# A change to a kernel

A Trainium2 kernel in raw Bass for eight cores. Each change is traced through the code before it is run; then its result is given, and at the end why.

## The inputs

From the reference program:

~~~python
D_MODEL = 2048
BATCH = 2
SEQ = 4096
DEPTH = 1
HEAD_DIM = 128
HEADS_PER_GROUP = 8
DILATED_GROUPS = ((128, 1), (512, 4), (2048, 16))
N_ATTN_GROUPS = len(DILATED_GROUPS)
ATTN_QKV = N_ATTN_GROUPS * HEADS_PER_GROUP * HEAD_DIM
ATTN_OUT = HEADS_PER_GROUP * HEAD_DIM
BLK = 128
ROPE_THETA = 500000.0
ROT_DIM = HEAD_DIM // 4
POOL_SIZES = (2, 4, 8, 16)
POOL_WIDTH = D_MODEL // 2
POOL_GROUP = POOL_WIDTH // len(POOL_SIZES)
IN_COLS = 3 * ATTN_QKV + ATTN_OUT + 2 * POOL_WIDTH + 2 * D_MODEL
NORM_EPS = 1e-6
kernel_name = "hybrid_dilated_attn_pool_gated_merge"
def setup_inputs(seed: int = 0) -> dict:
    key = jax.random.key(seed)
    ks = jax.random.split(key, 12)
    f = jnp.float32
    x = jax.random.normal(ks[0], (BATCH, SEQ, D_MODEL), f)
    norm_gain = 1.0 + 0.02 * jax.random.normal(ks[1], (D_MODEL,), f)
    w_in = jax.random.normal(ks[2], (D_MODEL, IN_COLS), f) * D_MODEL ** -0.5
    b_gates = 0.02 * jax.random.normal(ks[3], (2 * D_MODEL,), f)
    q_norm_gain = 1.0 + 0.02 * jax.random.normal(ks[4], (HEAD_DIM,), f)
    k_norm_gain = 1.0 + 0.02 * jax.random.normal(ks[5], (HEAD_DIM,), f)
    pool_maps = jax.random.normal(ks[6], (len(POOL_SIZES), POOL_GROUP, POOL_GROUP), f) * POOL_GROUP ** -0.5
    pool_scale = 1.0 + 0.1 * jax.random.normal(ks[7], (POOL_WIDTH,), f)
    w_branch_attn = jax.random.normal(ks[8], (ATTN_OUT, D_MODEL), f) * ATTN_OUT ** -0.5
    w_branch_pool = jax.random.normal(ks[9], (POOL_WIDTH, D_MODEL), f) * POOL_WIDTH ** -0.5
    w_out = jax.random.normal(ks[10], (D_MODEL, D_MODEL), f) * D_MODEL ** -0.5
    return {"x": x, "norm_gain": norm_gain, "w_in": w_in, "b_gates": b_gates,
            "q_norm_gain": q_norm_gain, "k_norm_gain": k_norm_gain,
            "pool_maps": pool_maps, "pool_scale": pool_scale,
            "w_branch_attn": w_branch_attn, "w_branch_pool": w_branch_pool, "w_out": w_out}
~~~

## The kernel

This version passes the check below. Parts that the changes do not touch are left out, as marked.

~~~python
from collections import defaultdict, namedtuple
from contextlib import ExitStack
import numpy as np
import ml_dtypes
import concourse.bass as bass
import concourse.mybir as mybir
from concourse.bass_utils import run_bass_kernel_spmd
F32 = mybir.dt.float32
BF16 = mybir.dt.bfloat16
AF = mybir.ActivationFunctionType
ALU = mybir.AluOpType
D = 2048
KC = 16
W0 = 512
SEQ = 4096
EPS = 1e-6
NHEAD = 8
SQ128 = float(np.sqrt(128.0))
BQ, BK, BV, BZA, BU, BZP, BG = 0, 24, 48, 72, 80, 88, 96
C_QG, C_KG, C_PS, C_BG, C_IC, C_GN, C_QH, C_KH = 0, 1, 2, 10, 42, 106, 122, 123
NCST = 124
# ... lines 22 to 33 left out
WROW = {k: i for i, k in enumerate(weight_rows())}
# ... lines 35 to 40 left out
NVST, NKST = 7, 5
FIRST = 4
class Kind:
    def __init__(self, name, n, late, hl, halo, own, stat):
        self.name, self.n, self.late, self.hl = name, n, late, hl
        self.own = own
        self.halo = []
# ... lines 48 to 51 left out
        assert r in (0, 16)
        self.nh = len(self.halo)
# ... lines 54 to 63 left out
def _masks(kd):
# ... lines 65 to 76 left out
    if kd.late:
        halo = ((k < kd.hl) & (k >= kd.hl + m - 128)).astype(np.float32)
# ... lines 79 to 92 left out
KINDS = [
# ... lines 94 to 113 left out
NOUT = max(kd.n for kd in KINDS)
XCOLS = max(kd.xcols for kd in KINDS)
NTB = max(kd.ntab for kd in KINDS)
NMSK = 512 * max(len(kd.masks) for kd in KINDS)
# ... lines 118 to 124 left out
class Common:
    def __init__(self, nc):
# ... lines 127 to 129 left out
        self.cst, o = self.put(nc, "cst", o, [128, NCST + 4], F32)
# ... lines 131 to 136 left out
        halo = [kd for kd in KINDS if kd.nh]
# ... lines 138 to 151 left out
        for i in range(8):
            t, o = self.put(nc, f"xs{i}", o, [128, 2 * W0], F32)
# ... lines 154 to 157 left out
def layout(nc, kd, com):
    n_, LATE, HL, NH = kd.n, kd.late, kd.hl, kd.nh
    base, limit = com.base, com.limit
    M = Bag()
    up = up32
    def one(name, off, shape, dt):
        n = int(np.prod(shape[1:])) * (2 if dt == BF16 else 4)
        assert off % 32 == 0 and off + n <= limit, (kd.name, name, off, n, limit)
        return nc.alloc_sbuf_tensor_at("s_" + kd.name + name, shape, dt, offset=base + off), up(off + n)
    def many(name, k, off, shape, dt):
        ts = []
        for i in range(k):
            t, off = one(f"{name}{i}", off, shape, dt)
            ts.append(t)
        return ts, off
    o = com.end
    M.sq, o = many("sq", 2, o, [128, 512], BF16)
    M.rr, o = many("rr", 2, o, [128, 512], F32)
    HW = 16 + n_
    o_hO = o
    M.hO, o = one("hO", o, [128, KC, HW], BF16)
    o_hL = o_hend = o
    if LATE:
        M.hL, o = one("hL", o, [128, KC, 16, LATE // 16], BF16)
    OW = com.ow
    M.w = list(com.w)
    if NH:
        t, o = many("w", 12, OW + 4096 * FIRST, [128, KC, 128], BF16)
        X = OW + 8 * 4096
    else:
        t, o = many("wl", 2, o_hend, [128, KC, 128], BF16)
        assert o <= OW
        r, o = many("w", 2, OW + 4096 * FIRST, [128, KC, 128], BF16)
        t, X = t + r, o
    M.w += t
    M.xs = list(com.xs)
    M.hR, M.acc = com.hR, com.acc
    M.sqf = [com.sqf]
    if NH:
        M.kst, o = many("kst", NKST, o, [128, 512], BF16)
        M.vst, o = many("vst", kd.nvst, o, [128, 768 if HL < 128 else 512], BF16)
        assert o + halo_rooms(kd)[1] <= com.o_hR
        offs = [0, o, o + up(2 * KC * kd.size[1]), com.o_hR, o]
        M.hT = [com.hR[:, :, 0:kd.size[0]]]
        M.hT += [one(f"hT{c}", offs[c], [128, KC, kd.size[c]], BF16)[0] for c in range(1, NH)]
        x1, off = many("xt", 8, o_hO, [128, 2 * kd.size[1]], F32)
        M.xs += x1
        M.rsb0, off = one("rsb_0", off, [128, W0], F32)
        M.erow, off = one("erow", off, [1, W0], BF16)
# ... lines 207 to 220 stand in the diff
    M.ez, o = many("ez", 2, o, [128, 512], F32)
    o_pT = X
    M.E, o = many("E", 4, o, [128, 512], BF16)
    M.Es, o = many("Es", 2, o, [128, 256], BF16)
    M.S16, o = one("S16", o, [128, n_], BF16)
    def early(o):
        M.o_msk = o
        M.msk, o = one("msk", o, [128, 512 * len(kd.masks)], BF16)
        M.o_vT = o
        M.vT, o = many("vT", 2, o, [128, VTW], BF16)
        M.tabb, o = one("tabb", o, [128, 2, kd.ntab], BF16)
        M.rotb, o = one("rotb", o, [128, kd.nx], BF16)
        M.qS, o = many("qS", 4, o, [128, n_], BF16)
        return o
    kS, vS = [None] * 3, [None] * 3
    M.kS, M.vS = kS, vS
    def keys0(o):
        kS[0], o = many("kS0", 2, o, [128, K0W], BF16)
        return o
    def values0(o):
        vS[0], o = many("v0", 2, o, [128, NV0, 128], BF16)
        return o
    def keys1(o):
        kS[1], o = many("kS1", 2, o, [128, K1W], BF16)
        return o
    def values1(o):
        vS[1], o = many("v1", 2, o, [128, 4 * NV1, 128], BF16)
        return o
    def group2(o):
        kS[2], o = many("k2", 2, o, [128, K2W], BF16)
        vS[2], o = many("v2", 2, o, [128, NV2, 128], BF16)
# ... lines 252 to 264 left out
    M.aT, o = one("aT", o, [128, NHEAD, n_], BF16)
    if NH:
        need = 1024 * len(kd.masks) + 4 * VTW + 4 * kd.ntab + 2 * kd.nx + 8 * n_ + 4 * K0W + 64
        o_top = (limit - need) // 32 * 32
        assert o_top >= max(o, com.o_hR + 16384), (kd.name, o_top, o)
        o = keys0(early(o_top))
    o_end2 = o
    if not NH:
        x1, off = many("xt", 3, X, [128, 2 * kd.size[1]], F32)
        M.xs += x1
        t, off = one("sqfy", off, [128, 2 * W0], F32)
        M.sqf.append(t)
        M.rsb0, off = one("rsb_0", off, [128, W0], F32)
        M.rsb, off = many("rsb", 2, off, [128, W0], F32)
        M.erow, off = one("erow", off, [1, W0], BF16)
        assert off <= M.o_msk
    UW = M.UW = 16 + n_
    M.dT, o_d = one("dT", o_dT, [128, 8, n_], BF16)
    assert o_d + 64 <= (o_aT if NH else o_k2)
    M.u0, o = many("u0", 2, o_hL if LATE else M.o_vT, [128, UW], F32)
    M.ue, o = many("ue", 1, o, [128, UW], F32)
    assert not LATE or o <= OW
    t, o = one("ue1", M.o_vT if LATE else o, [128, UW], F32)
    M.ue.append(t)
    M.pm, o_tz = one("pmw", o, [128, KC * 128], BF16)
    M.pT, o = one("pT", o_pT, [128, 8, n_], BF16)
    M.mT, o = one("mT", o, [128, KC, n_], BF16)
    assert o <= o_dT
    M.dfix, _ = one("dfix", o_d, [128, 16], F32)
    M.xr, o = many("xr", 4, o_dT, [128, 512], F32)
    M.ob, o = many("ob", 3, o, [128, 512], F32)
# ... lines 296 to 302 stand in the diff
    out, order = [], []
    def weight(key):
        order.append(key)
        return len(order) - 1
    def span(back):
        return ([(-back, back)] if back else []) + kd.own
    if kd.nh:
        v = [weight(("b", BV + 16 + h)) for h in range(NHEAD)]
        k = [weight(("b", BK + 16 + h)) for h in range(NHEAD)]
        for cs in ([0], [1], [2], [3], [4])[0:kd.nh]:
            for what, ws in (("v", v), ("k", k)):
                for h in range(NHEAD):
                    for c in cs:
                        out.append((what, h, 2, c, 0, kd.size[c], ws[h]))
    for h in range(NHEAD):
        units = []
        for g in range(3):
            back = (128, 512, 0)[g] if kd.late else 0
            for what, blk in (("K", BK), ("V", BV), ("Q", BQ)):
                sp = kd.own if what == "Q" else span(back)
                units.append((what, g, ("b", blk + 8 * g + h), sp))
        units.append(("Z", 0, ("b", BZA + h), kd.own))
        if not kd.nh and h == 0:
# ... lines 326 to 328 left out
            for m in range(len(kd.own)):
                for (what, g, _, sp), w in zip(first, ws):
                    out.append((what, h, g, m, *sp[m], w))
        for what, g, key, sp in units:
            w = weight(key)
            for m, (a, n) in enumerate(sp):
                out.append((what, h, g, m, a, n, w))
    for b in range(8):
        w = weight(("b", BU + b))
        for m, (a, n) in enumerate(cut(0, 16 + kd.n)):
            out.append(("U", b, 0, m, a, n, w))
    for b in range(8):
        w = weight(("b", BZP + b))
        for m, (a, n) in enumerate(kd.own):
            out.append(("P", b, 0, m, a, n, w))
    for b in range(KC):
        for g in range(2):
            w = weight(("b", BG + 16 * g + b))
            for m, (a, n) in enumerate(kd.own):
                out.append(("G", b, g, m, a, n, w))
        w = weight(("y", b))
        for m, (a, n) in enumerate(kd.own):
            for g in range(2):
                out.append(("Y", b, g, m, a, n, w))
    for b in range(16):
        w = weight(("o", b))
        for m, (a, n) in enumerate(kd.own):
            out.append(("O", b, 0, m, a, n, w))
    return out, order
def jobs_of(kd, g, M):
    n_, NH, HL = kd.n, kd.nh, kd.hl
    C16 = n_ // 16
    hb = 1 if kd.late else 0
    out = []
    def pair(kb, vb, qa, qall, qb, mask):
        n0, n1 = qa[1], qb[1]
        mm = [(kb[0], qa[0], 0, n0), (kb[2], qb[0], n0, n1), (kb[1], qall, 256, n0 + n1)]
        pv = [(vb[1], 256, 0, n0 + n1, True, False), (vb[0], 0, 0, n0, False, n1 == 0), (vb[2], n0, n0, n1, False, True)]
        return dict(nq=n0 + n1, mask=mask, halves=2, mm=[x for x in mm if x[3]], pv=[x for x in pv if x[3]])
# ... lines 368 to 374 stand in the diff
            n0, n1 = kr(b), max(kr(b + 1), 0)
            p = b - 1 if b + hb else b
            jobs.append(pair([kb(p), kb(b), kb(b + 1)], [vb(p), vb(b), vb(b + 1)], (q(128 * b, n0), n0),
                             q(128 * b, n0 + n1), (q(128 * b + 128, n1), n1), "full" if b + hb else "cut"))
            jobs[-1]["sum"] = (lambda t, b=b, w=n0 + n1: t[:, 128 * b:128 * b + w]), (lambda t, w=n0 + n1: t[:, 0:w])
        for j in range(0, len(jobs), 2):
            js = jobs[j:j + 2]
            w = sum(x["nq"] for x in js)
            out.append((js, lambda t, j=j, w=w: t[:, 256 * j:256 * j + w], lambda t, w=w: t[:, 0:w]))
    elif g == 1:
# ... lines 385 to 391 stand in the diff
        for r in range(4):
            p = -1 if hb else 0
            jobs.append(pair([kb(r, p), kb(r, 0), kb(r, 1)], [vb(r, p), vb(r, 0), vb(r, 1)], (q(L * r, 128), 128),
                             q(L * r, 128 + n1), (q(L * r + 128, n1), n1), "full" if hb else "cut"))
            jobs[-1]["sum"] = (lambda t, r=r, w=128 + n1: t[:, r:4 * w:4]), (lambda t, w=128 + n1: t[:, 0:w])
        w = 128 + n1
        for J in range(2):
            out.append((jobs[2 * J:2 * J + 2],
                        lambda t, J=J, w=w: t[:, 0:4 * w].rearrange("p (l r) -> p r l", r=4)[:, 2 * J:2 * J + 2],
                        lambda t, w=w: t[:, 0:2 * w].rearrange("p (r l) -> p r l", r=2)))
        if L > 256:
            e = L - 256
            mm, pv = [], []
            for r in range(4):
                mm += [(kb(r, 1), q(L * r + 256, e), e * r, e), (kb(r, 2), q(L * r + 256, e), 256 + e * r, e)]
                pv += [(vb(r, 1), e * r, e * r, e, True, False), (vb(r, 2), 256 + e * r, e * r, e, False, True)]
            dv = lambda t, e=e: t[:, 1024:1024 + 4 * e].rearrange("p (l r) -> p r l", r=4)
            sv = lambda t, e=e: t[:, 0:4 * e].rearrange("p (r l) -> p r l", r=4)
# ... lines 410 to 416 stand in the diff
            for pq in range(2):
                r = 2 * bi + pq
                c = 2 * C16 * pq
                for b in range(2):
# ... lines 421 to 427 stand in the diff
            part = (lambda t, bi=bi: t[:].rearrange("p (l b r) -> p r b l", r=8, b=2)[:, 2 * bi:2 * bi + 2],
                    lambda t: t[:, 0:4 * C16].rearrange("p (r b l) -> p r b l", r=2, b=2))
            jobs.append(dict(nq=4 * C16, mask="mix", halves=2, mm=mm, pv=pv, sum=part))
        w = 8 * C16
        for J in range(2):
            out.append((jobs[2 * J:2 * J + 2],
                        lambda t, J=J: t[:].rearrange("p (l b r) -> p r b l", r=8, b=2)[:, 4 * J:4 * J + 4],
                        lambda t, w=w: t[:, 0:w].rearrange("p (r b l) -> p r b l", r=4, b=2)))
# ... lines 436 to 442 stand in the diff
            dv = lambda t, r0=r0, k=k: t[:].rearrange("p (l r) -> p r l", r=16)[:, r0:r0 + k]
            sv = lambda t, k=k: t[:, 0:C16 * k].rearrange("p (r l) -> p r l", r=k)
            part = (lambda t, dv=dv: dv(t)[0:C16]), (lambda t, sv=sv: sv(t)[0:C16])
            out.append(([dict(nq=C16 * k, mask="own", halves=1, mm=mm, pv=pv, sum=part)], dv, sv))
    return out
Job = namedtuple("Job", "u no job c0 grp first last dv sv")
class Plan:
    def __init__(self, kd, M):
        self.kd, self.M = kd, M
        raw, self.worder = stream(kd)
        nown = len(kd.own)
        self.NP = len(raw)
        self.ns1 = sum(r[0] in "vk" for r in raw)
        self.nfirst = self.ns1 if kd.nh else 7 * nown
        self.raw = {s for s, r in enumerate(raw[0:self.nfirst]) if r[3] == 0}
        self.last = {}
        begin = {}
        for s, (what, i, g, m, a, n, w) in enumerate(raw):
            if what in "KVQ":
                self.last[(what, 3 * i + g)] = s
                begin.setdefault(3 * i + g, s)
        self.u_begin = begin
        s3 = self.s3 = next(s for s, r in enumerate(raw) if r[0] == "U")
# ... lines 466 to 468 left out
        for u in range(24):
            first = 3
            if not kd.nh and u < 3:
# ... lines 472 to 484 left out
        assert [self.qk_at[s] for s in sorted(self.qk_at)] == list(range(len(self.jobs)))
# ... lines 486 to 579 left out
        self.scn = {}
# ... lines 581 to 591 left out
        self.gno = {(self.pieces[q].i, self.pieces[q].g, self.pieces[q].m): i for i, q in enumerate(self.gat)}
# ... lines 593 to 598 left out
    def xpos(self, c, j):
        if self.kd.nh:
# ... lines 601 to 605 left out
class Sems:
    def __init__(self, nc, es):
        def sem(name):
            return es.enter_context(nc.semaphore("s_" + name))
        def ring(name, k):
            return [sem(f"{name}{i}") for i in range(k)]
        self.x, self.w = ring("x_landed", 16), ring("w_landed", 16)
        self.cst, self.msk, self.tab, self.pm = sem("cst_landed"), sem("msk_landed"), ring("tab_landed", 2), sem("pm_landed")
        self.ks, self.vs = ring("k_spilled", NKST), ring("v_spilled", NVST)
        self.lk, self.lv = ring("halo_k_landed", 2), ring("halo_v_landed", 2)
        self.tv = [ring(f"v{g}_turned", 2) for g in range(3)]
        self.xr, self.ob = ring("xr_landed", 4), ring("out_written", 3)
        self.ones, self.con, self.clr, self.vz = sem("ones_set"), sem("consts_made"), sem("pads_cleared"), sem("vst_cleared")
        self.ga, self.gd = sem("gain_act"), sem("gain_dve")
        self.sqx, self.acc, self.stat = sem("x_squared"), sem("x_summed"), sem("x_sum_spread")
        self.rsl, self.rs, self.sc, self.late, self.halo = (
            sem("rms_log"), sem("rms_made"), sem("x_scaled"), sem("late_copied"), sem("pool_halo_set"))
        self.mm, self.hs, self.qk, self.pv, self.mp = (
            sem("projected"), sem("head_summed"), sem("scored"), sem("weighted"), sem("mapped"))
        self.bank = ring("bank_empty", 8)
# ... lines 626 to 631 stand in the diff
    NH, nown = kd.nh, len(kd.own)
    have_w, have_x = set(), set()
    def x_ready(c, kc):
        if (c, kc) not in have_x:
            have_x.add((c, kc))
            t.wait_ge(s.sc, P.scn[(c, kc)])
    def raw_ready(kc):
        if ("raw", kc) not in have_x:
            have_x.add(("raw", kc))
# ... lines 641 to 665 left out
            t.matmul(ps[b][:, 0:n], lhsT=M.ones[:], rhs=sq, start=True, stop=True).then_inc(s.hs, 1)
    def scores(j):
        J = P.jobs[j]
        h, g = J.u // 3, J.u % 3
        b, use = P.qk[j]
        if use:
            t.wait_ge(s.bank[b], use)
        need = max(P.ropes[("K", J.u)], P.ropes[("Q", J.u)])
        if g == 2 and NH:
# ... lines 675 to 684 stand in the diff
        J = P.jobs[j]
        h, g = J.u // 3, J.u % 3
        E = M.E[j % 4]
        if J.first:
            b, use = P.nu[J.grp]
            if use:
                t.wait_ge(s.bank[b], use)
        t.wait_ge(s.tv[g][h % 2], 16 * (h // 2 + 1))
        if g == 2 and NH:
            t.wait_ge(s.lv[h % 2], 16 * (h // 2 + 1))
        t.wait_ge(s.mk, j + 1)
        pv = J.job["pv"]
        for k, (vap, e1, cc, n, st, sp) in enumerate(pv):
            v = vap(M.vS[g][h % 2])
            ins = t.matmul(ps[P.nu[J.grp][0]][:, J.c0 + cc:J.c0 + cc + n], lhsT=v, rhs=E[0:v.shape[0], e1:e1 + n], start=st, stop=sp)
            if k == len(pv) - 1:
                ins.then_inc(s.pv, 1)
    def den_sum(h, m):
        b, use = P.de[(h, m)]
        a, n = kd.own[m]
# ... lines 705 to 707 left out
    def pool_map(q):
        p = P.pieces[q]
        b, use = P.map[q]
        t0, n = kd.own[p.m]
# ... lines 712 to 725 left out
    def ready(q):
# ... lines 727 to 732 left out
        if p.what == "U" and p.a == 0 and p.i == 0:
            t.wait_ge(s.halo, 1)
# ... lines 735 to 740 left out
        if p.what == "O" and p.i == 0:
            t.wait_ge(s.mT, nown * (KC - 1) + p.m + 1)
        if p.a < 0 and "late" not in have_x:
            have_x.add("late")
            t.wait_ge(s.late, 16 + 4 * (NH - 1))
    def project(q, kc):
# ... lines 747 to 753 left out
        elif p.what in "vk":
            x_ready(p.m, kc)
            rhs = M.hT[p.m][:, kc, :]
        elif p.what in "KVQZ":
# ... lines 758 to 766 left out
        elif p.what in "PG":
# ... lines 768 to 773 left out
        ins = t.matmul(ps[p.bank][:, 0:n], lhsT=lhs, rhs=rhs, start=kc == 0, stop=kc == steps - 1)
        if kc == steps - 1:
            ins.then_inc(s.mm, 1)
# ... lines 777 to 816 left out
def act_program(e, K):
    kd, M, P, s, ps = K.kd, K.M, K.P, K.s, K.ps
    NH, nown, n_ = kd.nh, len(kd.own), kd.n
    late = kd.late
# ... lines 821 to 834 left out
    def rms(c):
# ... lines 836 to 839 left out
        if c > 2:
            e.wait_ge(s.sc, P.scn[(c - 2, KC - 1)])
# ... lines 842 to 850 left out
    def square_head(q):
# ... lines 852 to 855 left out
        e.wait_ge(s.mm, q + 1)
        e.activation(out=M.sq[i % 2][:, 0:p.n], in_=ps[p.bank][:, 0:p.n], func=AF.Square).then_inc(s.sq, 1)
    def rnorm(q):
# ... lines 859 to 861 left out
        rr = M.rr[i % 2]
# ... lines 863 to 869 left out
        e.activation(out=rr[:, 0:n], in_=rr[:, 0:n], func=AF.Exp, scale=-0.5).then_inc(s.rr, 1)
    def halo_values(q):
# ... lines 872 to 875 left out
        if v >= kd.nvst:
            e.wait_ge(s.vs[v % kd.nvst], 16 * (v // kd.nvst))
        e.wait_ge(s.mm, q + 1)
        dst, src = K.halo_view(p)
        e.copy(out=dst(M.vst[v % kd.nvst]), in_=src(ps[p.bank][:, 0:p.n])).then_inc(s.bank[p.bank], 1)
    def spill(q):
# ... lines 882 to 884 left out
        r0, r1 = kd.halo[p.m]
        if p.what == "k":
            k = P.kno[q]
            c = kd.hl * r0
            e.dma_start(out=K.k2d[p.i, :, c:c + p.n], in_=M.kst[k % NKST][:, 0:p.n]).then_inc(s.ks[k % NKST], 16)
        else:
            v = P.vno[q]
            e.dma_start(out=K.v2d[p.i, :, 128 * r0:128 * r1],
                        in_=M.vst[v % kd.nvst][:, 0:128 * (r1 - r0)]).then_inc(s.vs[v % kd.nvst], 16)
    def values(q):
        p = P.pieces[q]
        u = 3 * p.i + p.g
        if u == 0 and p.m == 0:
            e.wait_ge(s.clr, 2)
# ... lines 899 to 901 left out
        e.wait_ge(s.mm, q + 1)
        dst, src = K.value_view(p)
        e.copy(out=dst(M.vT[u % 2]), in_=src(ps[p.bank][:, 0:p.n])).then_inc(s.bank[p.bank], 1)
    def gate(q):
# ... lines 906 to 912 left out
        e.wait_ge(s.mm, q + 1)
# ... lines 914 to 919 left out
    def exps(j):
        J = P.jobs[j]
# ... lines 922 to 928 left out
    def take_first(j):
        J = P.jobs[j]
        if J.u >= 3:
            e.wait_ge(s.aT, J.u // 3)
        e.wait_ge(s.pv, j + 1)
        b = P.nu[J.grp][0]
        e.copy(out=J.dv(M.NUM), in_=J.sv(ps[b])).then_inc(s.bank[b], 1)
    def invert(h, m):
        a, n = kd.own[m]
        b, use = P.de[(h, m)]
        e.wait_ge(s.dn, nown * h + m + 1)
# ... lines 940 to 942 left out
    def pool_input(q):
# ... lines 944 to 951 left out
        e.wait_ge(s.mm, q + 1)
        e.copy(out=M.u0[p.i % 2][:, p.a:p.a + p.n], in_=ps[p.bank][:, 0:p.n]).then_inc(s.bank[p.bank], 1)
    def pool_gate(q):
# ... lines 955 to 961 left out
        e.wait_ge(s.mm, q + 1)
        e.activation(out=M.tz[z % 2][:, 0:p.n], in_=ps[p.bank][:, 0:p.n], func=AF.Tanh, scale=0.5).then_inc(s.tz, 1)
    def merge_gate(q):
        nonlocal ng
        p = P.pieces[q]
        if ng >= M.NTG:
            o = P.pieces[P.gat[ng - M.NTG]]
            e.wait_ge(s.mT, o.i * nown + o.m + 1)
        e.wait_ge(s.mm, q + 1)
        col = KC * p.g + p.i
        e.activation(out=M.tg[ng % M.NTG][:, 0:p.n], in_=ps[p.bank][:, 0:p.n], func=AF.Tanh,
                     bias=M.halfb[:, col:col + 1], scale=0.5).then_inc(s.bank[p.bank], 1)
# ... lines 974 to 1005 left out
def dve_program(v, K):
    kd, M, P, s, ps = K.kd, K.M, K.P, K.s, K.ps
    NH, nown, n_ = kd.nh, len(kd.own), kd.n
    late = kd.late
    nclr = npl = nes = 0
# ... lines 1011 to 1024 left out
    def scale_x(c, kc):
        m, pt = kd.size[c], kd.pitch[c]
        xv = M.xs[P.xpos(c, kc // 2)][:, pt * (kc % 2):pt * (kc % 2) + m]
        if kc == 0:
            v.wait_ge(s.rs, c + 1)
            if NH and c < NH and c >= 3:
                done = (0,) if c == 3 else (1, 2)
                v.wait_ge(s.mm, 1 + max(q for q, p in enumerate(P.pieces) if p.what in "vk" and p.m in done))
                v.wait_ge(s.late, 16 if c == 3 else 24)
            if NH and c == NH:
                v.wait_ge(s.late, 16)
                v.wait_ge(s.sc, P.scn[(2, KC - 1)])
                v.wait_ge(s.bank[P.pieces[NHEAD - 1].bank], P.pieces[NHEAD - 1].use + 1)
        if c < NH:
            dst = M.hT[c][:, kc, :]
        else:
            a = kd.own[c - NH][0]
            dst = M.hO[:, kc, 16 + a:16 + a + m]
        v.scalar_tensor_tensor(out=dst, in0=xv, scalar=M.gsc[:, kc:kc + 1], in1=K.rms_tile(c)[:, 0:m], op0=ALU.mult,
                               op1=ALU.mult).then_inc(s.sc, 1)
    def late_raw(k):
        r0, r1 = kd.halo[0]
# ... lines 1047 to 1051 left out
        v.tensor_tensor(out=M.hL[:, k, r0:r1, :], in0=cutv(M.hT[0][:, k, :]), in1=cutv(M.rsb0[:, 0:kd.size[0]]),
                        op=ALU.mult).then_inc(s.late, 1)
    def late_copy(c):
        r0, r1 = kd.halo[c]
        v.wait_ge(s.sc, P.scn[(c, KC - 1)])
        for k in range(0, KC, 4):
            src = M.hT[c][:, k:k + 4].rearrange("p k (r l) -> p k r l", l=kd.hl)[:, :, :, kd.hl - 32:kd.hl]
            v.tensor_copy(out=M.hL[:, k:k + 4, r0:r1, :], in_=src).then_inc(s.late, 1)
    def raw_values(q):
        p = P.pieces[q]
        n = p.n
        v.wait_ge(s.clr, K.nclr0)
        v.wait_ge(s.rs, 1)
        v.wait_ge(s.mm, q + 1)
        dst, src = K.value_view(p)
        v.tensor_tensor(out=dst(M.vT[(3 * p.i + p.g) % 2]), in0=src(ps[p.bank][:, 0:n]), in1=src(M.rsb0[:, 0:n]),
                        op=ALU.mult).then_inc(s.bank[p.bank], 1)
    def halo_values(q):
# ... lines 1070 to 1074 left out
        if no >= kd.nvst:
            v.wait_ge(s.vs[no % kd.nvst], 16 * (no // kd.nvst))
        v.wait_ge(s.rs, 1)
        v.wait_ge(s.mm, q + 1)
        dst, src = K.halo_view(p)
        v.tensor_tensor(out=dst(M.vst[no % kd.nvst]), in0=src(ps[p.bank][:, 0:n]), in1=src(M.rsb0[:, 0:n]),
                        op=ALU.mult).then_inc(s.bank[p.bank], 1)
    def normed(q):
# ... lines 1083 to 1085 left out
        fit = lambda ap: ap
        if p.what == "k":
            no = P.kno[q]
            if no >= NKST:
                v.wait_ge(s.ks[no % NKST], 16 * (no // NKST))
            dst, col = M.kst[no % NKST][:, 0:n], C_KH
        else:
            u = 3 * p.i + p.g
            if u == 0:
                v.wait_ge(s.clr, K.nclr0)
            if p.m == 0:
                o = u - 4 if p.what == "Q" else u - 6
                if o >= 0:
                    v.wait_ge(s.qk, P.unit_jobs[o])
            if p.what == "K":
                col = C_KH if p.g == 2 else C_KG
                back = (128, 512, 0)[p.g] if late else 0
# ... lines 1103 to 1109 stand in the diff
            else:
                col = C_QH if p.g == 2 else C_QG
                r = (1, 4, 16)[p.g]
                dst = M.qS[u % 4][:, p.a:p.a + n]
                if r > 1:
# ... lines 1115 to 1120 stand in the diff
    def rope(key):
        nonlocal rope_no
        if key[0] == "H":
            h, part = key[1] // kd.hp, key[1] % kd.hp
            hi, w = 1, 16 * kd.hl
            a, b = w * part // kd.hp, w * (part + 1) // kd.hp
            st, n, t0 = M.kS[2][h % 2][:, a:b], b - a, 2 * n_ + a
            v.wait_ge(s.lk[h % 2], 16 * (h // 2 + 1))
        else:
            what, u = key
            g, h = u % 3, u // 3
            hi = g // 2
            back = (128, 512, 0)[g] if late else 0
            if what == "K":
                o0 = 16 * kd.hl if g == 2 else back
                st, n, t0 = M.kS[g][h % 2][:, o0 - back:o0 + n_], back + n_, 0 if g == 2 else late - back
            else:
                st, n, t0 = M.qS[u % 4][:, 0:n_], n_, (late, kd.nx, n_)[g]
# ... lines 1139 to 1144 stand in the diff
        v.wait_ge(s.tab[hi], 16)
        tc = lambda p0, p1: M.tabb[p0:p1, 0, t0:t0 + n]
        ts = lambda p0, p1: M.tabb[p0:p1, 1, t0:t0 + n]
        v.tensor_tensor(out=M.rotb[p:p + 32, 0:n], in0=st[p + 32:p + 64], in1=ts(p + 32, p + 64),
                        op=ALU.mult).then_inc(s.rope, 1)
        v.tensor_tensor(out=M.rotb[p + 32:p + 64, 0:n], in0=st[p:p + 32], in1=ts(p, p + 32),
                        op=ALU.mult).then_inc(s.rope, 1)
        v.wait_ge(s.rope, rope_no + 2)
        v.tensor_tensor(out=st[p:p + 64], in0=st[p:p + 64], in1=tc(p, p + 64), op=ALU.mult).then_inc(s.rope, 1)
# ... lines 1154 to 1156 left out
        assert rope_no == P.ropes[key]
    def masks(j):
        nonlocal nes
        J = P.jobs[j]
        b, use = P.qk[j]
        view = K.job_view(J)
        if j == 0:
            v.wait_ge(s.msk, 16)
        mo = K.mask_at[J.job["mask"]]
        E = M.E[j % 4]
        v.wait_ge(s.bank[b], use + 1)
        v.tensor_tensor(out=view(E), in0=view(E), in1=view(M.msk[:, mo:mo + 512]), op=ALU.mult).then_inc(s.mk, 1)
        nq, g, h = J.job["nq"], J.u % 3, J.u // 3
        dst, src = J.job["sum"]
        v.wait_ge(s.mk, j + 1)
        if g == 0:
            if h:
                v.wait_ge(s.fn, h)
            v.tensor_tensor(out=dst(M.DEN), in0=E[:, 256:256 + nq], in1=E[:, 0:nq], op=ALU.add).then_inc(s.sm, 1)
            return
        Es = E
        if J.job["halves"] == 2:
# ... lines 1179 to 1183 left out
        v.tensor_tensor(out=dst(M.DEN), in0=src(Es), in1=dst(M.DEN), op=ALU.add).then_inc(s.sm, 1)
    def round_sum(h):
        v.wait_ge(s.sm, P.unit_jobs[3 * h + 2])
        if h:
            v.wait_ge(s.dn, nown * h)
        v.tensor_copy(out=M.S16[:], in_=M.DEN[:]).then_inc(s.rd, 1)
    def take(j):
        J = P.jobs[j]
# ... lines 1192 to 1196 left out
        v.tensor_tensor(out=J.dv(M.NUM), in0=J.sv(ps[b]), in1=J.dv(M.NUM), op=ALU.add).then_inc(s.bank[b], 1)
    def gate(q):
# ... lines 1199 to 1203 left out
        v.tensor_tensor(out=M.sz[:, p.a:p.a + p.n], in0=ps[p.bank][:, 0:p.n], in1=M.ez[zi % 2][:, 0:p.n],
                        op=ALU.mult).then_inc(s.bank[p.bank], 1)
    def finish(h):
# ... lines 1207 to 1209 left out
        v.wait_ge(s.fe, nown * (h + 1))
        v.tensor_tensor(out=M.NUM[:], in0=M.NUM[:], in1=M.DEN[:], op=ALU.mult).then_inc(s.fn, 1)
# ... lines 1212 to 1215 left out
        v.tensor_tensor(out=M.aT[:, h, :], in0=M.NUM[:], in1=M.sz[:], op=ALU.mult).then_inc(s.aT, 1)
    def pool_block(q):
# ... lines 1218 to 1232 left out
        for step in range(gq + 1):
            lo = 2 * sh - 1
# ... lines 1235 to 1242 left out
        v.scalar_tensor_tensor(out=M.dT[:, blk, :], in0=cur[:, 16:UW], scalar=1.0 / ksz, in1=M.u0[blk % 2][:, 16:UW],
                               op0=ALU.mult, op1=ALU.subtract).then_inc(s.pl, 1)
        v.tensor_tensor(out=M.dfix[:], in0=cur[:, 16:32], in1=M.cst[:, C_IC + 16 * gq:C_IC + 16 * gq + 16],
                        op=ALU.mult).then_inc(s.pl, 1)
# ... lines 1247 to 1250 left out
    def pool_out(q):
# ... lines 1252 to 1257 left out
        v.scalar_tensor_tensor(out=tz, in0=tz, scalar=1.0, in1=ps[p.bank][:, 0:n], op0=ALU.add,
                               op1=ALU.mult).then_inc(s.bank[p.bank], 1)
        v.wait_ge(s.bank[p.bank], p.use + 1)
        v.wait_ge(s.mp, z + 1)
        v.scalar_tensor_tensor(out=M.pT[:, p.i, t0:t0 + n], in0=ps[b][:, 0:n], scalar=M.pshalf[:, p.i:p.i + 1], in1=tz,
                               op0=ALU.mult, op1=ALU.mult).then_inc(s.bank[b], 1)
    def merge(q):
# ... lines 1265 to 1267 left out
        tg = [M.tg[k % M.NTG][:, 0:n] for k in gates]
        b, full = P.freed(P.gat[gates[p.g]])
        v.wait_ge(s.bank[b], full)
        v.wait_ge(s.mm, q + 1)
        v.scalar_tensor_tensor(out=tg[p.g], in0=tg[p.g], scalar=1.0, in1=ps[p.bank][:, 0:n], op0=ALU.add,
                               op1=ALU.mult).then_inc(s.bank[p.bank], 1)
        if p.g:
# ... lines 1275 to 1277 left out
            v.tensor_tensor(out=M.mT[:, p.i, a:a + n], in0=tg[0], in1=tg[1], op=ALU.add).then_inc(s.mT, 1)
    def output(q):
# ... lines 1280 to 1284 left out
        v.wait_ge(s.mm, q + 1)
        v.scalar_tensor_tensor(out=M.ob[k % 3][:, 0:p.n], in0=ps[p.bank][:, 0:p.n], scalar=0.5, in1=M.xr[k % 4][:, 0:p.n],
                               op0=ALU.mult, op1=ALU.add).then_inc(s.bank[p.bank], 1)
    def clear(k):
        x, lo, hi = K.pads[k]
        v.memset(x[:, lo:hi], 0.0).then_inc(s.clr, 1)
    for q in range(P.NP + 1):
# ... lines 1292 to 1309 left out
        if NH and q == P.last_sc:
            v.wait_ge(s.sc, P.scn[(P.chunks - 1, KC - 1)])
            for k in range(K.nclr0):
                clear(k)
# ... lines 1314 to 1318 left out
            gate(q - 1)
        elif w == "U" and q - 1 == P.pool_pieces[P.pieces[q - 1].i][-1]:
            pool_block(q - 1)
        elif w == "P":
            pool_out(q - 1)
        elif w == "Y":
            merge(q - 1)
        elif w == "O":
            output(q - 1)
# ... lines 1328 to 1338 stand in the diff
                v.wait_ge(s.ks[k], P.ks_end[k])
            for k in range(kd.nvst):
                v.wait_ge(s.vs[k], P.vs_end[k])
            for k in range(K.nclr0, K.nclr):
                clear(k)
        for key in P.rope_at.get(q, ()):
            rope(key)
def pool_program(g, K):
    kd, M, P, s = K.kd, K.M, K.P, K.s
    NH = kd.nh
    if NH and kd.hl < 128:
        for k in range(kd.nvst):
            g.memset(M.vst[k][:], 0.0).then_inc(s.vz, 1)
    for k, key in enumerate(P.worder):
        if k < FIRST:
            continue
        sl = P.wslot(k)
        if not NH and k == 7:
# ... lines 1357 to 1362 stand in the diff
            o = k - 8 if k >= P.first16 + 8 else k - 16
            g.wait_ge(s.mm, P.wlast[o] + 1)
        g.dma_start(out=M.w[sl].rearrange("p k n -> p (k n)"), in_=K.wst[WROW[key]]).then_inc(s.w[sl], 16)
        if k == P.first16 + 12:
            if NH:
                g.wait_ge(s.late, 16 + 4 * (NH - 1))
                g.wait_ge(s.sc, len(P.scn))
                g.tensor_copy(out=M.hO[:, :, 0:16], in_=M.hL[:, :, :, kd.late // 16 - 1]).then_inc(s.halo, 1)
            else:
                g.memset(M.hO[:, :, 0:16], 0.0).then_inc(s.halo, 1)
# ... lines 1373 to 1378 left out
def sp_program(e, K):
    kd, M, P, s = K.kd, K.M, K.P, K.s
    NH, nown, n_ = kd.nh, len(kd.own), kd.n
    def load_x(c, j):
# ... lines 1383 to 1385 left out
        if P.xval[(c, j)] > 16:
# ... lines 1387 to 1391 left out
            if (o[0], 0) in P.scn:
                e.wait_ge(s.sc, P.scn[(o[0], 2 * o[1] + 1)])
# ... lines 1394 to 1410 left out
    def halo_back(h):
        if h >= 2:
            e.wait_ge(s.pv, P.unit_jobs[3 * h - 4])
        e.dma_start(out=M.kS[2][h % 2][:, 0:16 * kd.hl], in_=K.k2d[h, :, 0:16 * kd.hl]).then_inc(s.lk[h % 2], 16)
# ... lines 1415 to 1422 left out
    e.wait_ge(s.sc, len(P.scn))
    tables()
    if NH:
        e.wait_ge(s.mm, P.ns1)
        for k in range(NKST):
            e.wait_ge(s.ks[k], P.ks_end[k])
        for k in range(kd.nvst):
            e.wait_ge(s.vs[k], P.vs_end[k])
# ... lines 1431 to 1450 left out
    last = 16 * nown
    for k in range(last):
        eb, m = k // nown, k % nown
        t0, n = kd.own[m]
# ... lines 1455 to 1461 left out
class Kernel:
    def __init__(self, nc, kd, T, ps, s, com):
        self.kd, self.ps, self.s = kd, ps, s
        M = self.M = layout(nc, kd, com)
        M.cst, M.pshalf, M.halfb, M.gsc, M.ones, M.onesf = com.cst, com.pshalf, com.halfb, com.gsc, com.ones, com.onesf
        self.P = Plan(kd, M)
        self.xc, self.wst, self.pm_d, self.msk_d, self.tabb_d, self.out_d, self.k2d, self.v2d = (
            T[k] for k in ("xc", "wst", "pm", "msk", "tabb", "out", "k2d", "v2d"))
        self.mask_at = {k: 512 * i for i, k in enumerate(kd.masks)}
        K0W, K1W, K2W = M.kw
        pads = [(x, 0, M.VTW) for x in M.vT] + [(x, (128 if kd.late else 0) + kd.n, K0W) for x in M.kS[0]]
        early = 0 if kd.nh else 1
        pads += [(x, kd.nx, K1W) for x in M.kS[1][0:early]]
        self.pads = [x for x in pads if x[1] < x[2]]
        self.nclr0 = len(self.pads)
# ... lines 1477 to 1482 stand in the diff
        M = self.M
        if 2 * self.kd.size[c] <= W0:
            return [M.sqf[0][:, 0:W0], M.sqf[0][:, W0:2 * W0]]
        return M.sqf
    def add_no(self, c, j):
        return 8 * c + j
    def rms_tile(self, c):
        return self.M.rsb[(c - 1) % 2] if c else self.M.rsb0
    def halo_view(self, p):
        hl = self.kd.hl
        r0, r1 = self.kd.halo[p.m]
        w = 128 * (r1 - r0)
# ... lines 1495 to 1498 left out
    def value_view(self, p):
        kd, M = self.kd, self.M
        a, n, g = p.a, p.n, p.g
        back = (128, 512, 0)[g] if kd.late else 0
# ... lines 1503 to 1507 left out
        r = 4 if g == 1 else (8 if kd.nh else 16)
        wd = 128 * M.NV1 if g == 1 else 128
# ... lines 1510 to 1514 left out
    def job_view(self, J):
# ... lines 1516 to 1520 left out
        rows = self.kd.n // 16
        return lambda t: t[0:rows, 0:nq]
def build_program():
    nc = bass.Bass("TRN2", target_bir_lowering=False)
    T = {}
    T["kind"] = nc.dram_tensor("kind", [1, 1], mybir.dt.int32, kind="ExternalInput").ap()
    T["xc"] = nc.dram_tensor("xc", [128, XCOLS], F32, kind="ExternalInput").ap()
    T["wst"] = nc.dram_tensor("wst", [len(WROW), 128, KC * 128], F32, kind="ExternalInput").ap()
    T["wf"] = nc.dram_tensor("wf", [FIRST, 128, KC * 128], F32, kind="ExternalInput").ap()
    T["pm"] = nc.dram_tensor("pm", [128, KC * 128], F32, kind="ExternalInput").ap()
    T["cst"] = nc.dram_tensor("cst", [128, NCST], F32, kind="ExternalInput").ap()
    T["msk"] = nc.dram_tensor("msk", [128, NMSK], BF16, kind="ExternalInput").ap()
    T["tabb"] = nc.dram_tensor("tabb", [128, 2, NTB], BF16, kind="ExternalInput").ap()
    T["out"] = nc.dram_tensor("out", [16, 128, NOUT], F32, kind="ExternalOutput").ap()
    T["k2d"] = nc.dram_tensor("k2d", [NHEAD, 128, 2048], BF16, kind="Internal").ap()
    T["v2d"] = nc.dram_tensor("v2d", [NHEAD, 128, 2048], BF16, kind="Internal").ap()
    with ExitStack() as es:
        s = Sems(nc, es)
        ps = [es.enter_context(nc.psum_tensor(f"ps{i}", [128, 512], F32)) for i in range(8)]
# ... lines 1540 to 1549 left out
        with nc.Block() as block:
# ... lines 1551 to 1554 left out
            def _(e):
                e.dma_start(out=com.cst[:, 0:NCST], in_=T["cst"]).then_inc(s.cst, 16)
                r = e.value_load(T["kind"][0:1, 0:1])
                e.wait_ge(s.con, 3)
                for j in range(8):
# ... lines 1560 to 1562 left out
                    dst = com.acc if j == 0 else (com.sqfx, com.sqf)[j % 2]
                    if j > 2:
                        e.wait_ge(s.acc, j - 2)
                    e.activation(out=dst[:], in_=com.xs[j][:], func=AF.Square).then_inc(s.sqx, 1)
                choose(e, act_program, r)
            @block.vector
            def _(v):
# ... lines 1570 to 1572 left out
                v.wait_ge(s.cst, 16)
                v.tensor_scalar_mul(out=com.gsc[:], in0=com.cst[:, C_GN:C_GN + 16], scalar1=float(np.sqrt(D))).then_inc(s.con, 1)
                v.tensor_scalar_mul(out=com.pshalf[:], in0=com.cst[:, C_PS:C_PS + 8], scalar1=0.5).then_inc(s.con, 1)
                v.tensor_scalar_mul(out=com.halfb[:], in0=com.cst[:, C_BG:C_BG + 32], scalar1=0.5).then_inc(s.con, 1)
# ... lines 1577 to 1592 left out
            def _(g):
                r = g.value_load(T["kind"][0:1, 0:1])
                for k in range(FIRST):
                    if k < 3:
                        g.wait_ge(s.x[(2, 6, 7)[k]], 16)
                    g.dma_start(out=com.w[k][:].rearrange("p k n -> p (k n)"), in_=T["wf"][k]).then_inc(s.w[k], 16)
                choose(g, pool_program, r)
            @block.sync
            def _(e):
                for j in range(8):
                    e.dma_start(out=com.xs[j][:], in_=T["xc"][:, 2 * W0 * j:2 * W0 * j + 2 * W0]).then_inc(s.x[j], 16)
# ... lines 1604 to 1638 left out
def _unpack_core(out, core):
    b, k = CORES[core]
    n = KINDS[k].n
    return b, STARTS[core % 4], out[:, :, 0:n].reshape(D, n).T
def kernel(x, norm_gain, w_in, b_gates, q_norm_gain, k_norm_gain, pool_maps, pool_scale,
# ... lines 1644 to 1651 left out
    pm = np.ascontiguousarray(pmaps.reshape(4, 2, 128, 256).transpose(2, 0, 1, 3).reshape(128, KC * 128))
    bf = ml_dtypes.bfloat16
    in_maps = []
    for core in range(8):
        b, k = CORES[core]
        kd = KINDS[k]
        start, n = STARTS[core % 4], kd.n
        own = start + np.arange(n)
        toks = []
        for r0, r1 in kd.halo:
            toks.append((start - 16 * kd.hl + 16 * np.arange(kd.hl)[None, :] + np.arange(r0, r1)[:, None]).reshape(-1))
        nh = len(toks)
        toks += [own[a:a + m] for a, m in kd.own]
        xc = np.zeros((128, XCOLS), np.float32)
        for i, t in enumerate(toks):
            p = kd.pitch[i]
# ... lines 1668 to 1676 stand in the diff
        for i, m in enumerate(kd.masks.values()):
            msk[:, 512 * i:512 * i + 512] = m
        cst = np.zeros((128, NCST), np.float32)
        cst[:, C_QG] = f(q_norm_gain)[PERM]
        cst[:, C_KG] = f(k_norm_gain)[PERM]
        cst[:, C_QH] = f(q_norm_gain)[PERM2]
        cst[:, C_KH] = f(k_norm_gain)[PERM2]
        cst[:, C_PS:C_PS + 8] = f(pool_scale).reshape(8, 128).T
        cst[:, C_BG:C_BG + 32] = f(b_gates).reshape(32, 128).T
        ic = np.zeros((4, 16), np.float32)
        for gq in range(4):
            kk = 2 ** (gq + 1)
            ic[gq] = 1.0 / np.minimum(np.arange(16) + 1, kk) if start == 0 else 1.0 / kk
        cst[:, C_IC:C_IC + 64] = ic.reshape(1, 64)
        cst[:, C_GN:C_GN + 16] = f(norm_gain).reshape(16, 128).T
        wf = np.ascontiguousarray(wst[[WROW[key] for key in stream(kd)[1][0:FIRST]]])
        in_maps.append({"kind": np.full((1, 1), k, np.int32), "xc": xc, "wst": wst, "wf": wf, "pm": pm, "cst": cst,
                        "msk": msk.astype(bf), "tabb": tabb.astype(bf)})
    res = run_bass_kernel_spmd(nc, in_maps, core_ids=list(range(8)))
    out = np.zeros((2, SEQ, D), np.float32)
    for core in range(8):
        b, s, o = _unpack_core(res.results[core]["out"], core)
        out[b, s:s + len(o)] = o
    return out
~~~

## The check

Each version is built for the chip and then run in the instruction-level simulator with its race detector on. The run must end, and the outputs must be finite and agree with the reference within bounds. A version can fail by a data race, a semaphore race, a deadlock, NaN or inf, wrong values, a read of memory that it has not written, or a refusal by the build. The simulator fills memory that was never written with NaN and refuses most reads of bytes that still belong to an earlier tile. The race detector takes semaphore waits and drains, with what follows from them, as order. Queue order serves between TensorE's matmuls and transposes, except in the row-tile case below; on another engine it does not order a compute instruction's write after an earlier compute instruction's read, whatever the distance. It also counts as data races, when nothing orders them, two engines on one PSUM bank and 32-partition quadrant, reads included; two matmuls from different row tiles of one tiling mode into one bank and quadrant; and two Pool instructions in which different Q7 cores both read or both write the same 16 partitions, the cores being counted from each operand's start partition. A wait on an engine's compute instruction covers its earlier compute instructions. Most reads of SBUF or PSUM bytes last written under another tensor's name are refused, padding included.

## Change 1, to the kernel above

~~~diff
--- before.py
+++ after.py
@@ -207,14 +207,14 @@
         assert off <= o_hend
         M.rsb, o = many("rsb", 2, com.o_acc_end, [128, W0], F32)
         assert o <= com.top, (kd.name, o, com.top)
-    K2W = 16 * HL + (1024 if NH else n_)
+    K2W = 16 * HL + (1024 if NH else 2048)
     NV2 = (16 if NH else 0) + (8 if NH else 16)
     NV0 = M.NV0 = -(-n_ // 128) + (1 if LATE else 0)
     NV1 = M.NV1 = -(-(kd.nx // 4) // 128)
     VTW = M.VTW = max(128 * NV0, 512 * NV1, 128 * (NV2 - (16 if NH else 0)))
     K0W, K1W = 128 * NV0, 512 * NV1
     M.kw = (K0W, K1W, K2W)
-    o = X
+    o = o_x = X
     M.NUM, o = one("NUM", o, [128, n_], F32)
     M.DEN, o = one("DEN", o, [128, n_], F32)
     M.sz, o = one("sz", o, [128, n_], F32)
@@ -296,7 +296,10 @@
     omax = max(m for _, m in kd.own)
     M.NTG = 2 * len(kd.own) + 1
     M.tz, o = many("tz", 2, o_tz if NH else o_k2, [128, omax], F32)
-    M.tg, o = many("tg", M.NTG, o if NH else o_end2, [128, omax], F32)
+    M.tg, o = many("tg", M.NTG if NH else M.NTG - 1, o if NH else o_end2, [128, omax], F32)
+    if not NH:
+        t, o = one("tgx", o_x - up(4 * omax), [128, omax], F32)
+        M.tg.append(t)
     return M
 Piece = namedtuple("Piece", "what i g m a n w bank use")
 def stream(kd):
@@ -368,7 +371,7 @@
     if g == 0:
         kb = lambda b: lambda ks: ks[:, 128 * (b + hb):128 * (b + hb) + 128]
         kr = lambda b: min(128, n_ - 128 * b)
-        vb = lambda b: lambda vs: vs[0:kr(b) if b >= 0 else 128, b + hb, :]
+        vb = lambda b: lambda vs: vs[:, b + hb, :]
         q = lambda lo, n: lambda qs: qs[:, lo:lo + n]
         jobs = []
         for b in range(0, -(-n_ // 128), 2):
@@ -385,7 +388,7 @@
         L = n_ // 4
         kb = lambda r, b: lambda ks: ks[:, 512 * (b + hb) + r:512 * (b + hb) + 512:4]
         kr = lambda b: min(128, L - 128 * b)
-        vb = lambda r, b: lambda vs: vs[0:kr(b) if b >= 0 else 128, M.NV1 * r + b + hb, :]
+        vb = lambda r, b: lambda vs: vs[:, M.NV1 * r + b + hb, :]
         n1 = kr(1)
         q = lambda lo, n: lambda qs: qs[:, lo:lo + n]
         jobs = []
@@ -410,7 +413,7 @@
             out.append(([dict(nq=4 * e, mask="mix", halves=2, mm=mm, pv=pv, sum=(dv, sv))], dv, sv))
     elif NH:
         o0 = 16 * HL
-        qp = lambda qs: qs[:].rearrange("p (b r l) -> p r b l", b=2, r=8)
+        qp = lambda qs: qs[:].rearrange("p (r b l) -> p r b l", b=2, r=8)
         jobs = []
         for bi in range(4):
             mm, pv = [], []
@@ -421,7 +424,7 @@
                     rw = r + 8 * b
                     mm.append((lambda ks, rw=rw: ks[:, HL * rw:HL * rw + 128], lambda qs, r=r, b=b: qp(qs)[:, r, b, :],
                                c + C16 * b, C16))
-                mm.append((lambda ks, r=r: ks[:, o0 + r:o0 + 1024:8], lambda qs, r=r: qp(qs)[:, r], 256 + c, 2 * C16))
+                mm.append((lambda ks, r=r: ks[:, o0 + r:o0 + 1024:8], lambda qs, r=r: qs[:, 2 * C16 * r:2 * C16 * (r + 1)], 256 + c, 2 * C16))
                 pv.append((lambda vs, r=r: vs[0:2 * C16, 16 + r, :], 256 + c, c, 2 * C16, True, False))
                 for b in range(2):
                     pv.append((lambda vs, rw=r + 8 * b: vs[0:HL, rw, :], c + C16 * b, c + C16 * b, C16, False, b == 1))
@@ -436,7 +439,7 @@
     else:
         for r0 in range(0, 16, 6):
             rs = range(r0, min(16, r0 + 6))
-            mm = [(lambda ks, r=r: ks[:, r:n_:16], lambda qs, r=r: qs[:, C16 * r:C16 * r + C16], C16 * (r - r0), C16)
+            mm = [(lambda ks, r=r: ks[:, r:2048:16], lambda qs, r=r: qs[:, C16 * r:C16 * r + C16], C16 * (r - r0), C16)
                   for r in rs]
             pv = [(lambda vs, r=r: vs[0:C16, r, :], C16 * (r - r0), C16 * (r - r0), C16, True, True) for r in rs]
             k = len(rs)
@@ -626,6 +629,7 @@
         self.sq, self.rr, self.rope, self.mk, self.es = sem("squared"), sem("rnorm_made"), sem("rope_step"), sem("masked"), sem("halves_added")
         self.sm, self.rd, self.dn = sem("job_summed"), sem("sums_rounded"), sem("den_summed")
         self.z, self.fe, self.fn, self.aT = sem("gate_step"), sem("den_inverted"), sem("num_divided"), sem("head_done")
+        self.qh = sem("half_of_q_normed")
         self.pl, self.dT, self.tz, self.mT = sem("pool_step"), sem("pooled"), sem("pool_gate_made"), sem("merged")
 def pe_program(t, K):
     kd, M, P, s, ps = K.kd, K.M, K.P, K.s, K.ps
@@ -675,10 +679,9 @@
             need = max(need, P.ropes[("H", kd.hp * h + kd.hp - 1)])
         t.wait_ge(s.rope, need)
         ks, qs = M.kS[g][h % 2], M.qS[J.u % 4]
-        rows = 128 if J.job["halves"] == 2 else kd.n // 16
         mm = J.job["mm"]
         for k, (kap, qap, e0, n) in enumerate(mm):
-            ins = t.matmul(ps[b][0:rows, e0:e0 + n], lhsT=kap(ks), rhs=qap(qs), start=True, stop=True)
+            ins = t.matmul(ps[b][:, e0:e0 + n], lhsT=kap(ks), rhs=qap(qs), start=True, stop=True)
             if k == len(mm) - 1:
                 ins.then_inc(s.qk, 1)
     def weighted(j):
@@ -1103,7 +1106,7 @@
                 o0 = 16 * kd.hl if p.g == 2 else back
                 dst = M.kS[p.g][p.i % 2][:, o0 + p.a:o0 + p.a + n]
                 if p.g and p.i < 2:
-                    v.wait_ge(s.clr, K.nclr if NH or p.i else K.nclr0)
+                    v.wait_ge(s.clr, K.nclr if NH or p.i or p.g == 2 else K.nclr0)
                 if p.a < 0:
                     fit = lambda ap: ap.rearrange("p (r l) -> p l r", r=16)
                     dst = dst.rearrange("p (l r) -> p l r", r=16)
@@ -1115,6 +1118,15 @@
                     dst = M.qS[u % 4][:].rearrange("p (r l) -> p r l", r=r)[:, :, p.a // r:(p.a + n) // r]
                     fit = lambda ap: ap.rearrange("p (l r) -> p r l", r=r)
         v.wait_ge(s.rr, i + 1)
+        if NH and p.what == "Q" and p.g == 2:
+            dst = M.qS[u % 4][:].rearrange("p (r b l) -> p b r l", r=8, b=2)[:, :, :, p.a // 16:(p.a + n) // 16]
+            fit = lambda ap: ap.rearrange("p (l b r) -> p b r l", b=2, r=8)
+            v.scalar_tensor_tensor(out=dst[:, 0], in0=fit(ps[p.bank][:, 0:n])[:, 0], scalar=M.cst[:, col:col + 1],
+                                   in1=fit(M.rr[i % 2][:, 0:n])[:, 0], op0=ALU.mult, op1=ALU.mult).then_inc(s.qh, 1)
+            v.scalar_tensor_tensor(out=dst[:, 1], in0=fit(ps[p.bank][:, 0:n])[:, 1], scalar=M.cst[:, col:col + 1],
+                                   in1=fit(M.rr[i % 2][:, 0:n])[:, 1], op0=ALU.mult,
+                                   op1=ALU.mult).then_inc(s.bank[p.bank], 1)
+            return
         v.scalar_tensor_tensor(out=dst, in0=fit(ps[p.bank][:, 0:n]), scalar=M.cst[:, col:col + 1],
                                in1=fit(M.rr[i % 2][:, 0:n]), op0=ALU.mult,
                                op1=ALU.mult).then_inc(s.bank[p.bank], 1)
@@ -1139,6 +1151,8 @@
             for q in P.tensor[key]:
                 b, full = P.freed(q)
                 v.wait_ge(s.bank[b], full)
+            if NH and what == "Q" and g == 2:
+                v.wait_ge(s.qh, nown * (h + 1))
         p = 64 * hi
         if rope_no:
             v.wait_ge(s.rope, rope_no)
@@ -1328,11 +1342,6 @@
         if NH and 1 <= q <= 8:
             late_raw(2 * q - 2)
             late_raw(2 * q - 1)
-        if not NH and q == 10:
-            v.wait_ge(s.mm, 7)
-            v.wait_ge(s.clr, K.nclr0)
-            for k in range(K.nclr0, K.nclr):
-                clear(k)
         if NH and q == P.ns1 + 6:
             v.wait_ge(s.mm, P.ns1)
             for k in range(NKST):
@@ -1357,6 +1366,10 @@
             for x, lo, hi in K.pads[0:K.nclr0]:
                 g.memset(x[:, lo:hi], 0.0).then_inc(s.clr, 1)
             g.wait_ge(s.x[P.xpos(1, 7)], P.xval[(1, 7)])
+        if not NH and k == 12:
+            g.wait_ge(s.sc, len(P.scn))
+            for x, lo, hi in K.pads[K.nclr0:]:
+                g.memset(x[:, lo:hi], 0.0).then_inc(s.clr, 1)
         if NH and k == 18:
             g.wait_ge(s.x[P.xpos(P.chunks - 1, 7)], P.xval[(P.chunks - 1, 7)])
         if k >= P.first16 + 8 or (NH and k >= 16):
@@ -1477,6 +1490,8 @@
         pads = [(x, kd.nx, K1W) for x in M.kS[1][early:]]
         if kd.nh:
             pads += [(x, 16 * kd.hl + kd.n, K2W) for x in M.kS[2]]
+        else:
+            pads += [(x, kd.n, K2W) for x in M.kS[2]]
         self.pads += [x for x in pads if x[1] < x[2]]
         self.nclr = len(self.pads)
     def square_tiles(self, c):
@@ -1668,9 +1683,11 @@
             v = xc[:, kd.xoff[i]:kd.xoff[i] + KC * p].reshape(128, KC, p)
             v[:, :, 0:len(t)] = x[b, t].reshape(len(t), KC, 128).transpose(2, 1, 0)
         perm = lambda k: own.reshape(-1, k).T.reshape(-1)
+        res = own.reshape(-1, 16).T
+        res = (res.reshape(2, 8, -1).transpose(1, 0, 2) if nh else res).reshape(-1)
         halo = np.concatenate(toks[0:nh]) if nh else own[0:0]
         tabb = np.zeros((128, 2, NTB), np.float32)
-        for i, pos in enumerate(((start - kd.late + np.arange(kd.late), own, perm(4)), (own, perm(16), halo))):
+        for i, pos in enumerate(((start - kd.late + np.arange(kd.late), own, perm(4)), (own, res, halo))):
             pos = np.concatenate(pos)
             tabb[64 * i:64 * i + 64, :, 0:len(pos)] = _table(pos)
         msk = np.zeros((128, NMSK), np.float32)
~~~

### Trace

1. Hunks in order.
- `K2W` grows from n to 2048 for the kind without halo. `o_x` names `X`.
- One `tg` buffer of that kind becomes `tgx` at `o_x - up(4 * omax)`.
- g 0 and g 1 `vb` take all 128 rows of `vS`.
- NH group 2 queries change from (b r l) to (r b l) order.
- Own-kind group 2 keys become `ks[:, r:2048:16]`.
- A semaphore `qh` is added.
- `scores` writes all 128 PSUM rows.
- `normed` on K with g == 2 waits `K.nclr` even for head 0.
- NH group 2 Q is normed in two instructions (`qh`, then the bank). `rope` waits `qh`.
- The DVE block at q == 10 that cleared late pads is removed. Pool clears them at k == 12 after `s.sc`.
- `kS[2]` pads n..2048 join the late pads. The host table order changes for NH.

2. Size of the kind without halo. The NH code cuts keys as `o0 + r:o0 + 1024:8` and pads `16 * kd.hl + kd.n` to `16 * HL + 1024`, so n is at most 1024 there. The g 1 branch `if L > 256` needs n above 1024, and three NH cores of at most 1024 leave at least 1024 of 4096 for the first core. One PSUM bank holds 512 fp32, so a piece is at most 512 wide. With n over 1024 the own kind has `nown` of at least 3; n of exactly 1024 would need three NH cores of exactly 1024, which would leave the NH pad terms pointless.

3. Full-row `vb`. Are rows past `kr(b)` finite, and is E zero there? `pads = [(x, 0, M.VTW) for x in M.vT]` clears the whole of each `vT`, so later leftovers are finite values of the same tensor. `masks` adds `E[:, 256:256 + nq]` and `E[:, 0:nq]` on all 128 rows into DEN, so the mask had to be zero on those rows already. The DMA turning `vT` into `vS` is left out; its extent is not visible.

4. Full-row `scores` for the own kind. `ks[:, r:2048:16]` names 128 columns, of which the first C16 are tokens and the rest pads n..2048. `job_view` returns `t[0:rows, 0:nq]` with rows n // 16, and `pv` keeps `vs[0:C16]`. The extra PSUM rows are not consumed in the printed lines. The pads still need a writer before the first read, which moves attention to `clr`.

5. NH query order. `qp` reads (r b l); for one r the columns 2*C16*r to 2*C16*(r+1) hold b then l, which matches `qp(qs)[:, r]`. The write view `p (r b l) -> p b r l` and the source `p (l b r) -> p b r l` pair token 16*l + 8*b + r with slot (r, b, l). The host reshapes 16 residues into (2, 8) and transposes to (8, 2), the same order. Each STT has one PSUM tensor input. `qh` gains 1 per Q piece, nown per head, so `v.wait_ge(s.qh, nown * (h + 1))` has the right count.

6. `clr` on the own kind. `nclr0` counts `vT`, `kS[0]` and `kS[1][0]` pads; pool makes these at k == 7. Late pads are any of `kS[1][1]` and two of `kS[2]`, since n is below 2048, so `nclr > nclr0`. Pool makes the late ones at k == 12, behind `g.wait_ge(s.sc, len(P.scn))`.

7. When does DVE ask for `K.nclr` first? Units of head 0 are K0 V0 Q0 K1 V1 Q1 K2 V2 Q2 Z. `self.nfirst = ... 7 * nown` and the loop `for m in range(len(kd.own)): for ... in zip(first, ws)` put seven units first, piece by piece. The slice is left out, but seven in list order ends with K2, and the Plan's `not kd.nh and u < 3` treats units 0 to 2 as begun there. So K2, m = 0 is piece 6 with weight 6. `normed(6)` has p.i = 0 and p.g = 2, so the new condition gives `v.wait_ge(s.clr, K.nclr)`.

8. What must pool do to reach k == 12? The own kind has eight weight tiles (four from `com.w`, two `wl`, two `w`), so reuse from k = 8 goes through `o = k - 8` and `g.wait_ge(s.mm, P.wlast[o] + 1)`. Weight 3 is last used in m = nown - 1. With nown = 3 that is piece 14 + 3 = 17, so k = 11 needs mm at 18. Before the late memsets, pool therefore needs PE to complete piece 17.

9. Can PE complete piece 17 while DVE stands in `normed(6)`? Among pieces 7 to 17, the K and Q ones are 7, 9, 10, 12, 13, 14, 16, 17. Their banks are freed by the last STT of `normed`, on the same in-order DVE queue, after piece 6. Holding piece 6 and these eight at once takes nine banks, and `self.bank = ring("bank_empty", 8)` has eight. Head sums need room too, and `M.rr` has only two tiles, which DVE must read before ACT refills them. PE cannot reach mm 18.

10. The scaling wait adds a second closed circle if any chunk is scaled behind `normed(6)`: pool waits for all of `s.sc`, and `scale_x` runs on that DVE queue. The scaling positions are in left-out lines 1292 to 1309, so step 9 carries the finding without it. The removed block had DVE make its own late clears at q == 10, and head 0 K2 asked only for `nclr0`, which pool gives at k == 7 with no mm wait. That path was free of the circle.

11. `tgx`. X is the end of the `r` tiles at OW + 16384, so X = OW + 24576. `tgx` covers up to 2048 bytes below X, inside `M.w[7]`, which spans X - 4096 to X. Weights for G, Y and O keep arriving in the eight tiles with distance 8, so ACT's tanh writes meet Pool's loads and PE's reads of tile 7. `merge_gate` waits mm and mT only, with no tie to that tile's load. This is a data race or a refused read, but in the merge phase, far later.

12. Ranking. The circle DVE `normed(6)` on `clr`, Pool at k = 11 on mm, PE on banks that DVE must free stands in head 0 on the kind without halo, on every schedule. The overlap of `tgx` with `M.w[7]` would come only after all heads. The forecast is a hang; the residual doubt is the hidden `first` slice, and without K2 in it the `tgx` race would be met instead.

Verdict before the run: it deadlocks (chance of passing: 4 in 100).

### Result

The version failed with a data race.

~~~text
RaceCondition: Single-core race (core 0)
WRITE(s_atgx_140) without proper synchronization with prior op WRITE(s_aw1_73) that updates s_w_landed7 to 208, but this WRITE only waited on s_w_landed7 >= 192. The prior op is SDMA packets on SWDGE queue 0 (qPoolDynamic) engines 0,1,2,3,4,5,6,7,8,9,10,11,12,13,14,15 (#104 on engine 0).
Prior Instruction I-46818 :  PL DMACopy out=[dt.bfloat16@s_aw1_73_set:[[2048, 128], [1, 2048]]] in=[dt.float32@wst_set+27000832:[[2048, 128], [1, 2048]]] queue=qPoolDynamic mode=Copy oob_is_err=True cce_op=AluOpType.bypass single_packet=False ant_dge_precooked=False  update:S[s_w_landed7]+=16
Current Instruction I-37221 : ACT Activation out=[dt.float32@s_atgx_140_set:[[512, 128], [1, 512]]] in=[dt.float32@ps1_set:[[512, 128], [1, 512]], dt.float32@s_halfb_45_set+1:[[32, 128], [1, 1]], 0.5, 0] func=ActivationFunctionType.Tanh  update:S[s_bank_empty1]++1
~~~

## Trying a fix

Step 11 found this. The s_atgx_140 writer is the merge gate's Tanh on ps1; s_aw1_73 is M.w[7]. The Tanh is covered to s_w_landed7 192, while Pool's load reaching 208 is unordered with it. The seventh buffer needs bytes idle during the merge, such as those of tz.

~~~diff
--- before.py
+++ after.py
@@ -299,5 +299,5 @@
     M.tg, o = many("tg", M.NTG if NH else M.NTG - 1, o if NH else o_end2, [128, omax], F32)
     if not NH:
-        t, o = one("tgx", o_x - up(4 * omax), [128, omax], F32)
+        t, o = one("tgx", o_k2, [128, omax], F32)
         M.tg.append(t)
     return M
~~~

tgx takes the bytes of tz[0], idle after the P pieces. Its first use is gate 6, the first G piece of b = 1. The mm wait there covers PE's Y matmuls of b = 0, which need every pT write, hence the end of pool_out's tz reads. dT, xr and ob end below o_k2 and no bytes are added. The wait for pT and the place of aT are left out, and a later fault may have been hidden. Chance of passing: 85 in 100.

The patched version passed the check.

The run confirms that `tgx` over tz[0] meets no race or refused read; the patched version was not run on a chip. The patch cures the fault by leaving `M.w[7]` to the weights, and adds no wait. It gives up no part of the change, but `tgx` now relies on the order that puts block 0's Y pieces behind `pool_out`. The wait for `pT` and the place of `aT` are left out, as the forecast says. The name `o_x` is now unused.

## Why change 1 failed

A write over bytes that a DMA also fills must be ordered with that load: either the load is issued only after the write, or the write waits for the load's completion. By the Trainium skill's DMA page, only the full count of the completion semaphore shows that the data has landed. The message shows that the Tanh had neither order with the load that reaches 208. Before the change all `tg` buffers of this kind lay from `o_end2` on, apart from the weight tiles.

A chip would be harmed: the skill's architecture overview calls unsynchronized access to one memory a real hazard. Whichever write lands later overwrites the other's bytes.

The trace in hindsight. Step 11 reached the fault. The forecast went wrong in step 12, which ranked a hang first.

That hang rested on step 7, "seven in list order ends with K2", an order the printed lines do not give. Step 12 then carried it as holding "on every schedule", though it named the hidden `first` slice as its doubt and the `tgx` race as what would be met otherwise. Core 0 ran past head 0 to the merge gates, so the circle did not close, and step 9's "PE cannot reach mm 18" and step 12's "on every schedule" were false. Step 7's "K2, m = 0 is piece 6" cannot hold together with the weight reuse of step 8 and the bank count of step 9; the left-out lines do not let the print settle which premise fails. The patched version keeps the same `clr` lines and passes, so it does not have that second fault.

The overlap could have been proved from print: `X` after `r`, the `o_x - up(4 * omax)` subtraction, Pool's continuing loads, and `merge_gate` with no `s.w` wait all show it. Hidden are the tile's turn, in `P.wslot`, and whether a hang would come first, in the `first` slice. Step 11 also left it open as "a data race or a refused read". If slots repeat every eight weights, `NTG` 7 puts the first use of `tgx` at weight 99, while Pool may issue load 103 into that tile once weight 95 is finished, so nothing orders that load with the write.

To carry over. When a buffer moves to an address computed backward from another region's end, find which tensor owns those bytes and whether its DMA loads continue while the buffer is used. Rank a fault proved by printed addresses and waits above one that needs an unseen order.
